# A change to a kernel

A Trainium2 kernel in raw Bass. Each change is traced through the code before it is run; then its result is given, and at the end why.

## The inputs

From the reference program:

~~~python
D_MODEL = 1024
BATCH = 1
SEQ = 256
DEPTH = 2
GRID_W = 64
CTX_LEN = 256
W_CONV = D_MODEL
W_LRU = D_MODEL
W_EVEN = W_CONV + W_LRU
N_LRU_HEADS = 8
LRU_HEAD_DIM = W_LRU // N_LRU_HEADS
CONV_WIDTH = 31
CONV_PAD = (15, 15)
SHORT_CONV_WIDTH = 4
SHORT_CONV_PAD = (2, 1)
LRU_C = 8.0
W_POOL = 2 * D_MODEL
POOL_WINDOWS = (2, 4, 8, 16)
N_POOL_GROUPS = len(POOL_WINDOWS)
POOL_GROUP_DIM = W_POOL // N_POOL_GROUPS
N_EVEN = (DEPTH + 1) // 2
N_ODD = DEPTH // 2
RMS_EPS = 1e-6
LN_EPS = 1e-5
DEPTH_2 = 1
A_HEADS = 4
A_DK = 128
A_DV = 128
A_KW = A_HEADS * A_DK
A_VW = A_HEADS * A_DV
A_CHUNK = 64
B_GROUPS = 4
B_GW = 128
B_W = B_GROUPS * B_GW
B_CHUNK = 2 * GRID_W
D_FF = -(-8 * D_MODEL // (3 * 256)) * 256
N_MOD = 6
EPS = 1e-6
CTX_STATE_COLS = 2 * A_KW + A_VW
IN_COLS = 3 * A_KW + 2 * A_VW + 2 * B_W + 2 * D_MODEL
_drawn_inputs = setup_inputs
def setup_inputs(seed=0):
    out = dict(first_inputs(seed))
    for name, value in second_inputs(seed + 1).items():
        if name != "x":
            out[name + "_2"] = value
    return out
def setup_inputs(seed=0):
    import zlib
    import numpy as np
    out = dict(_drawn_inputs(seed))
    spreads = {}
    factors = {'ev_conv_b': 8.0,
     'ev_ln_g': 5.793,
     'ev_ln_b': 21.59,
     'ev_b_r': 40.606,
     'ev_b_i': 21.451,
     'od_scale': 3.235,
     'ctx_2': 7.93,
     'c_ctx_2': 8.0,
     'b_mod_2': 5.358,
     'g_norm_a_2': 5.222,
     'ln_v_g_2': 8.0,
     'ln_v_b_2': 60.59,
     'b_s_2': 4.482}
    for name, (base, spread) in spreads.items():
        noise = np.random.default_rng([zlib.crc32(name.encode()), seed]).standard_normal(out[name].shape)
        drawn = base * np.exp(spread * noise) if base else spread * noise
        out[name] = __import__('jax').numpy.asarray(drawn.astype(out[name].dtype))
    for name, factor in factors.items():
        out[name] = (out[name] * factor).astype(out[name].dtype)
    return out
~~~

## The kernel

This version passes the check below. Parts that the changes do not touch are left out, as marked.

~~~python
from contextlib import ExitStack
import numpy as np
import concourse.bass as bass
from concourse import mybir
F32 = mybir.dt.float32
F32R = mybir.dt.float32r
I32 = mybir.dt.int32
ALU = mybir.AluOpType
ACT = mybir.ActivationFunctionType
P = 128
D = 1024
T = 256
KT = D // P
# ... lines 14 to 17 left out
GRID_W = 64
# ... lines 19 to 26 left out
FF = 2816
FT = FF // P
# ... lines 29 to 50 left out
ORDER = tiles_in_order()
TILE = {key: n for n, key in enumerate(ORDER)}
# ... lines 53 to 60 left out
        elif name in ("oa", "ob"):
            group = ("oab", t)
        elif name in ("d0", "d1", "d2"):
# ... lines 64 to 102 left out
        self.eng, self.sem, self.n = eng, sem, 0
    def do(self, ins):
        ins.then_inc(self.sem, 1)
        self.n = self.n + 1
        return self.n
    def sync(self, n=None):
        self.eng.wait_ge(self.sem, self.n if n is None else n)
def build(nc, ins, out):
    with ExitStack() as ctx:
        base = nc.sbuf_base + (-nc.sbuf_base) % 32
        def at(name, kib, shape, dt=F32):
            return nc.alloc_sbuf_tensor_at(name, [P] + shape, dt, offset=base + int(kib * 1024))
        def sem(name):
            return ctx.enter_context(nc.semaphore(name))
# ... lines 117 to 133 left out
        W = 94
# ... lines 135 to 138 left out
        def columns(n):
            used[0] += n
            assert used[0] <= 448
            return small[:, used[0] - n:used[0]]
        m0 = [at(f"m0_{k}", kib, [KT, 2 * P]) for k, kib in enumerate((48, 56, W, W + 8, W + 48, W + 56, W + 64, W + 96.25))]
# ... lines 144 to 174 left out
        sq1 = at("sq1", W + 8, [KT, T])
        t1 = at("t1", W + 56, [KT, T])
        dump = at("dump", W + 8, [D])
        PW = GRID_W + 16
        ROWS = T // GRID_W
        opad = at("opad", W + 16, [16, ROWS, PW])
        og = at("og", W + 36, [16, T])
        d_in = at("d_in", W + 52, [16, T])
# ... lines 183 to 188 stand in the diff
        yt = at("yt", W + 16, [4, 2, T])
        ctx2T = at("ctx2T", W, [KT, T])
        sqc = at("sqc", W + 16, [KT, T])
        sqx = at("sqx", W + 68, [KT, T])
        sq2 = at("sq2", W + 24, [KT, T])
# ... lines 194 to 220 left out
        ob = at("ob", W + 20, [HEADS, T])
# ... lines 222 to 225 left out
        ob_hi, ob_lo = at("ob_hi", W + 24, [HEADS, T], F32R), at("ob_lo", W + 28, [HEADS, T], F32R)
        m_hi, m_lo = at("m_hi", W + 60, [KT, T], F32R), at("m_lo", W + 88, [KT, T], F32R)
        mt = at("mt", W + 96.25, [2, 2, 2, T])
        sq4 = at("sq4", W, [KT, T])
        t4 = at("t4", W + 8, [KT, T])
# ... lines 231 to 236 stand in the diff
        xg = at("xg", W + 8, [KT, T])
        ps = [ctx.enter_context(nc.psum_tensor(f"ps{j}", [P, 2 * T], F32)) for j in range(BANKS)]
        px = [ctx.enter_context(nc.psum_tensor(f"px{j}", [P, 2 * T], F32)) for j in range(4)]
        raw_in = [sem(f"raw_in{j}") for j in range(RING)]
        w_hi_ready, w_lo_ready = sem("w_hi_ready"), sem("w_lo_ready")
        tile_done = sem("tile_done")
# ... lines 243 to 253 left out
        y_rounded, y_ready, ff_ready = sem("y_rounded"), sem("y_ready"), sem("ff_ready")
# ... lines 255 to 257 left out
        h_ready = sem("h_ready")
# ... lines 259 to 293 left out
        sg_dve, sg_act, sg_pe = sem("sg_dve"), sem("sg_act"), sem("sg_pe")
        stored = sem("stored")
        x3_ready = sem("x3_ready")
        ln_sq, ln_norm, ln_silu = sem("ln_sq"), sem("ln_norm"), sem("ln_silu")
        dve_step = sem("dve_step")
# ... lines 299 to 304 stand in the diff
        sc2 = [columns(KT), columns(KT)]
        sh2 = [columns(KT), columns(KT)]
        gate2, sc3, sh3, gate3 = columns(KT), columns(KT), columns(KT), columns(KT)
        tots, bls, mids, dec = columns(8), columns(16), columns(16), columns(16)
        lru_z, lru_nz, lru_nz2 = columns(2 * KT), columns(2 * KT), columns(2 * KT)
        lam_t = [columns(2 * KT) for _ in range(4)]
# ... lines 311 to 316 stand in the diff
        block = ctx.enter_context(nc.Block())
        def psum_of(name, t):
            return ps[PLACE[(name, t)][0]]
        def emptied(eng, name, t):
            bank, before = PLACE[(name, t)]
            eng.wait_ge(ps_free[bank], before + 1)
        def free_of(name, t):
            return ps_free[PLACE[(name, t)][0]]
        @block.sync
        def _(sp):
# ... lines 327 to 332 left out
            def weights(first, end):
                for n in range(first, end):
                    if n >= RING:
                        sp.wait_ge(tile_done, n - RING + 1)
# ... lines 337 to 348 left out
            weights(6, TILE[("gb", 4)] + RING)
# ... lines 350 to 352 left out
            weights(TILE[("gb", 4)] + RING, TILE[("og", 0)] + RING)
            sp.dma_start(ctx2T[:], ins["ctx2T"]).then_inc(in_ctx2, 16)
            weights(TILE[("og", 0)] + RING, TILE[("f", 0)] + RING)
# ... lines 356 to 358 left out
            weights(TILE[("f", 0)] + RING, NTILES)
            for n, (first, end) in enumerate(((0, 2), (2, 5), (5, 8))):
# ... lines 361 to 364 left out
        def _(pool):
            def loads(n):
# ... lines 367 to 369 left out
                elif n == 0:
# ... lines 371 to 373 left out
            def shifted_copies(t):
                emptied(pool, "va", t)
                if t >= 2:
                    pool.wait_ge(tile_done, TILE[("cv", t - 2)] + 1)
# ... lines 378 to 382 left out
            def add_up(bufs, signal, ready, n, step=1):
                before = [0] * len(bufs)
                for k in range(1, n):
                    for e, (dst, src) in enumerate(bufs):
                        pool.wait_ge(signal, ready + (step * k + e + 1 if step else 1))
# ... lines 388 to 395 left out
            for g in range(MOD_TILES // MOD_SLOTS):
                if g == 9:
                    pool.wait_ge(tile_done, TILE[("ou", 6)] + 1)
# ... lines 399 to 415 left out
        def _(pe):
# ... lines 417 to 436 left out
            def stats(bank, squares, ready, signal=sq_ready, tiles=KT, step=1):
                for k in range(tiles):
                    pe.wait_ge(signal, ready + step * k + 1)
# ... lines 440 to 442 left out
            def two_chunks(bank, squares, n, ready):
                pe.wait_ge(added, n)
                pe.matmul(bank[:, 0:T], ones, squares[:, 0, :], start=True, stop=False)
                pe.wait_ge(sq_ready, ready)
                pe.matmul(bank[:, 0:T], ones, squares[:, KT - 1, :], start=False, stop=True).then_inc(stat_done, 1)
# ... lines 448 to 456 left out
            def half(name, t, moving, width=T, ready=None, tiles=KT, first=True, last=True):
                w = weights(name, t)
                o = bank_of(name, t) if first else psum_of(name, t)
                for k in range(tiles):
                    if ready is not None:
                        pe.wait_ge(ready[0], ready[1] + k + 1)
                    mm = pe.matmul(o[:, 0:width], w[:, k, :], moving(k), start=(first and k == 0),
                                   stop=(last and k == tiles - 1))
                mm.then_inc(tile_done, 1)
# ... lines 466 to 473 left out
            def thirds(name, t, hi, lo, width=T, ready=None, tiles=KT, first=True, last=True):
                wh, wl = split_weights(name, t)
                o = bank_of(name, t) if first else psum_of(name, t)
                for k in range(tiles):
                    if ready is not None:
                        pe.wait_ge(ready[0], ready[1] + k + 1)
                    mm = three(o[:, 0:width], wh[:, k, :], wl[:, k, :], hi(k), lo(k), first and k == 0,
                               last and k == tiles - 1)
                mm.then_inc(tile_done, 1)
            def side_by_side(tiles, hi, lo, ready, take=True, last=True):
                for k in range(KT):
                    pe.wait_ge(ready[0], ready[1] + k + 1)
                    for name, t in tiles:
                        wh, wl = split_weights(name, t)
                        o = bank_of(name, t) if k == 0 and take else psum_of(name, t)
                        mm = three(o[:, 0:T], wh[:, k, :], wl[:, k, :], hi(k), lo(k), k == 0, last and k == KT - 1)
                        if k == KT - 1:
                            mm.then_inc(tile_done, 1)
            def keep_busy(n, bank=px[1]):
                for _ in range(n):
                    pe.matmul(bank[:, 0:P], ones, ones, start=True, stop=True)
# ... lines 495 to 500 left out
            def xb(t, k):
# ... lines 502 to 504 left out
                if k == KT - 1:
                    mm.then_inc(tile_done, 1)
# ... lines 507 to 529 left out
            def gates(head):
# ... lines 531 to 533 left out
                for b in range(4):
# ... lines 535 to 538 left out
                    mm.then_inc(tile_done if e == 1 and b == 3 else gates_pe, 1)
            def convolve(t):
# ... lines 541 to 547 left out
                mm.then_inc(tile_done, 1)
# ... lines 549 to 587 left out
            yb = (lambda k: yb_hi[:, k, :], lambda k: yb_lo[:, k, :])
            for t in range(4):
                thirds("ya", t, *ya, last=False, ready=(ya_ready, 0) if t == 0 else None)
            for t in range(4):
                thirds("yb", t, *yb, first=False, ready=(yb_ready, 0) if t == 0 else None)
            for t in range(4, KT):
# ... lines 594 to 606 stand in the diff
            for t in range(KT):
                w, o = weights("grp", t), bank_of("grp", t)
                pe.wait_ge(d_ready, t // 2 + 1)
                for e in range(2):
                    for k in range(4):
                        mm = pe.matmul(o[:, e * T:(e + 1) * T], w[:, 4 * e + k, :], d_in[:, 4 * (t // 2) + k, :],
                                       start=(k == 0), stop=(k == 3))
                mm.then_inc(tile_done, 1)
            for t0_ in range(0, KT, 4):
                for t in range(t0_, t0_ + 4):
                    thirds("oa", t, lambda k: y_hi[:, k, :], lambda k: y_lo[:, k, :], last=False,
                           ready=(y_ready, 0) if t == 0 else None)
                for t in range(t0_, t0_ + 4):
                    thirds("ob", t, lambda k: y_hi[:, KT + k, :], lambda k: y_lo[:, KT + k, :], first=False,
                           ready=(y_ready, KT) if t == 0 else None)
            both = ((h2o_hi, h2o_lo), (h2c_hi, h2c_lo))
            for t in range(4):
                wh, wl = split_weights("f", t)
                o = bank_of("f", t)
                for k in range(KT):
                    if t == 0:
                        pe.wait_ge(h_ready, KT + k + 1)
                    three(o[:, T:2 * T], wh[:, k, :], wl[:, k, :], h2c_hi[:, k, :], h2c_lo[:, k, :], k == 0, k == KT - 1)
                if t == 0:
                    two_chunks(px[0], sq2, 4, 4 * KT)
                    two_chunks(px[2], sqc, 4, 4 * KT)
            side_by_side([("f", t) for t in range(4)], lambda k: h2o_hi[:, k, :], lambda k: h2o_lo[:, k, :],
                         (h_ready, 2 * KT), take=False)
            def both_tokens(name, t):
                wh, wl = split_weights(name, t)
                o = bank_of(name, t)
                for s in range(2):
                    hi, lo = both[s]
                    for k in range(KT):
                        mm = three(o[:, s * T:(s + 1) * T], wh[:, k, :], wl[:, k, :], hi[:, k, :], lo[:, k, :], k == 0,
                                   k == KT - 1)
                mm.then_inc(tile_done, 1)
# ... lines 644 to 649 left out
            for s in range(2):
                for n in range(2):
                    for hd in range(HEADS):
                        if s == 0 and n == 0:
                            emptied(pe, "i", hd)
# ... lines 655 to 770 left out
            for t in range(HEADS):
                for name, hi, lo, ready in (("pa", oa_hi, oa_lo, oa_ready), ("pb", ob_hi, ob_lo, ob_ready)):
                    wh, wl = split_weights(name, t)
                    o = bank_of(name, t)
                    pe.wait_ge(ready, 1)
                    for e in range(2):
                        for k in range(4):
                            mm = three(o[:, e * T:(e + 1) * T], wh[:, 4 * e + k, :], wl[:, 4 * e + k, :], hi[:, k, :],
                                       lo[:, k, :], k == 0, k == 3)
                    mm.then_inc(tile_done, 1)
            wh, wl = split_weights("wo", 0)
            o = bank_of("wo", 0)
            for k in range(KT):
                pe.wait_ge(m_ready, k // 2 + 1)
                mm = three(o[:, 0:T], wh[:, k, :], wl[:, k, :], m_hi[:, k, :], m_lo[:, k, :], k == 0, k == KT - 1)
# ... lines 786 to 798 stand in the diff
                    thirds(name, t, lambda k: ff_hi[:, n * KT + k, :], lambda k: ff_lo[:, n * KT + k, :],
                           tiles=min(KT, FT - n * KT), first=(n == 0), last=(n == 2),
                           ready=(ff_ready, n * KT) if t == 0 else None)
            two_chunks(px[0], sq5, 8, 6 * KT)
        @block.scalar
        def _(act):
            S = Steps(act, act_step)
            split = [0]
            def highs(name, t):
                while split[0] < len(HALVED) and HALVED[split[0]] <= TILE[(name, t)]:
                    n = HALVED[split[0]]
                    act.wait_ge(raw_in[n % RING], 16 * (n // RING + 1))
                    if split[0] >= HI_RING:
                        act.wait_ge(tile_done, HALVED[split[0] - HI_RING] + 1)
                    act.activation(w_hi[split[0] % HI_RING][:], raw[n % RING][:], ACT.Copy).then_inc(w_hi_ready, 1)
                    split[0] += 1
            def done(name, t):
                highs(*ORDER[min(TILE[(name, t)] + RING - 2, NTILES - 1)])
                act.wait_ge(tile_done, TILE[(name, t)] + 1)
            def root_table():
                S.do(act.activation(warm, warm, ACT.Sqrt))
            def root_of_mean(stat, t, bank):
                act.wait_ge(stat_done, stat)
                act.activation(t, bank[:, 0:T], ACT.Sqrt, scale=1.0 / D, bias=eps_col).then_inc(sd_ready, 1)
            act.wait_ge(in_cc, 16)
            act.wait_ge(cc_clear, 1)
            act.activation(cc[:, :, 0:2], ccs.rearrange("p (k w) -> p k w", w=2), ACT.Silu).then_inc(cc_ready, 1)
# ... lines 826 to 833 left out
            for n in range(2):
                act.wait_ge(stat_done, n + 1)
                act.activation(t0[:, n, :], px[2 + n][:, 0:T], ACT.Sqrt, scale=1.0 / D, bias=eps_col).then_inc(sd_ready, 1)
            def rows_out(k):
# ... lines 838 to 840 left out
                act.activation(mrow[k % 2][:], px[k % 2][:, 0:2 * P], ACT.Copy).then_inc(mod0_out, 1)
            def first_high(k):
                for n, (src, w) in enumerate(((ctxT, 1), (xs, 0))):
                    act.wait_ge(pre0_ready, 2 * k + n + 1)
                    act.activation(h_hi[:, n, k, :], src[:, k, :], ACT.Identity, bias=modS[:, k, w:w + 1]).then_inc(h0_hi, 1)
            rows_out(0)
            rows_out(1)
            highs("xb", 0)
            for k in range(KT):
# ... lines 850 to 855 left out
                if k in (0, 1, 2):
                    highs("xb", k + 1)
                if k == 5:
                    highs("xb", 4)
            act.wait_ge(in_crow, 16)
            act.activation(c_row[:, 1, :], c_row[:, 1, :], ACT.Silu).then_inc(crow_ready, 1)
            def shifted(count, dst, src, shift):
                for k in range(KT):
                    act.wait_ge(pre_ready, count + k + 1)
                    act.activation(dst[:, k, :], src[:, k, :], ACT.Identity, bias=shift[:, k:k + 1]).then_inc(act_hi, 1)
            for t in range(KT):
                done("xb", t)
                act.activation(xpad[:, t, :, SCONV_LEFT:SCONV_LEFT + T],
                               psum_of("xb", t)[:].rearrange("p (s t) -> p s t", s=2), ACT.Copy) \
                   .then_inc(free_of("xb", t), 1)
# ... lines 871 to 875 left out
                act.activation(stmp[:, t % 4], xpad[:, t, :, 0:T], ACT.Identity, scale=col("ev_sconv_w", t),
                               bias=col("ev_sconv_b", t)).then_inc(tap_ready, 1)
            def vg_out(t):
# ... lines 879 to 881 left out
                act.activation(sg[:, t % 3, :], psum_of("vg", t)[:, 0:T], ACT.Sigmoid).then_inc(free_of("vg", t), 1)
            def conv_out(t):
                done("cv", t)
                act.activation(conv[:, t, :], psum_of("cv", t)[:, 0:T], ACT.Identity,
                               bias=col("ev_conv_b", t)).then_inc(free_of("cv", t), 1)
            def silu_out(name, t, dst):
                done(name, t)
                act.activation(dst[:, t, :], psum_of(name, t)[:, 0:T], ACT.Silu).then_inc(free_of(name, t), 1)
            def ga_out(t):
                done("ga", t)
                act.activation(ga[:, t, :], psum_of("ga", t)[:, 0:T], ACT.Copy).then_inc(free_of("ga", t), 1)
            def sigmoids(head):
# ... lines 894 to 896 left out
                for g in range(4):
                    if head % 2 and g == 3:
                        act.wait_ge(tile_done, TILE[("gate", p)] + 1)
                    else:
                        act.wait_ge(gates_pe, 7 * p + 4 * (head % 2) + g + 1)
                    d, dst, bias = g // 2, (li if g % 2 else lr), ("ev_b_i" if g % 2 else "ev_b_r")
                    act.activation(dst[:, PAIR_BUF[p] + head % 2, d, :], px[g][:, :], ACT.Sigmoid,
                                   bias=col(bias, KT * d + head)).then_inc(gates_out, 1)
            def exps_of(p, between):
                act.wait_ge(lru_cols, 1)
                for head in (2 * p, 2 * p + 1):
                    b = PAIR_BUF[p] + head % 2
                    act.wait_ge(gates_out, 4 * head + 4)
                    for dst, scale in ((la[:, b], lru_nz), (asq[head % 2], lru_nz2)):
                        if dst is not la and head >= 2:
                            act.wait_ge(prod_ready, head - 1)
                        for d in range(2):
                            c = slice(KT * d + head, KT * d + head + 1)
                            act.activation(dst[:, d, :], lr[:, b, d, :], ACT.Exp, scale=scale[:, c]).then_inc(exp_ready, 1)
                    act.wait_ge(exp_ready, 4 * head + 4)
                    for d in range(2):
                        c = slice(KT * d + head, KT * d + head + 1)
                        act.activation(lr[:, b, d, :], lr[:, b, d, :], ACT.Tanh, scale=lru_z[:, c]).then_inc(tanh_ready, 1)
# ... lines 920 to 941 left out
            highs("vg", 6)
# ... lines 943 to 950 left out
            highs("ga", 1)
# ... lines 952 to 961 left out
            highs("ga", 6)
            ga_out(3)
            conv_out(7)
            highs("ga", 7)
            roots(3)
            for k in range(KT):
                emptied(act, "cv", k)
# ... lines 969 to 971 left out
            for t in range(0, KT, 4):
                for n in range(t, t + 4):
                    emptied(act, "ga", n)
                act.activation(ga[:, t:t + 4, :], ga[:, t:t + 4, :], ACT.Silu).then_inc(ga_ready, 1)
            highs("gb", 4)
# ... lines 977 to 983 left out
            highs("gb", 5)
            def conv_silu(part):
                act.wait_ge(ln_norm, part + 1)
                for k in range(4 * part, 4 * part + 4):
                    act.activation(conv[:, k, :], conv[:, k, :], ACT.Silu, scale=col("ev_ln_g", k),
                                   bias=col("ev_ln_b", k)).then_inc(ln_silu, 1)
            def ya_high(part):
                act.wait_ge(ya_raw, part + 1)
                c = slice(4 * part, 4 * part + 4)
                act.activation(ya_hi[:, c, :], conv[:, c, :], ACT.Copy).then_inc(ya_rounded, 1)
            def yb_high(n, first, end):
                act.wait_ge(yb_raw, n)
                act.activation(yb_hi[:, first:end, :], gb[:, first:end, :], ACT.Copy).then_inc(yb_rounded, 1)
# ... lines 997 to 999 left out
            highs("gb", 6)
# ... lines 1001 to 1006 left out
            highs("ya", 3)
            yb_high(3, 5, KT)
            act.wait_ge(in_crow2, 32)
            for n in (0, 2):
                act.activation(c_row[:, n, :], c_row[:, n, :], ACT.Silu).then_inc(crow_ready, 1)
            def squares(name, t, dst):
# ... lines 1013 to 1030 stand in the diff
            for t in range(2 * KT):
                if t == 4:
                    act.wait_ge(in_ctx2, 16)
                    act.wait_ge(d_ready, 4)
                    for k in range(KT):
                        act.activation(sqx[:, k, :], ctx2T[:, k, :], ACT.Square).then_inc(sq_ready, 1)
                done("og", t)
                act.activation(og[:, t, :], psum_of("og", t)[:, 0:T], ACT.Silu).then_inc(free_of("og", t), 1)
            root_table()
            root_of_mean(6, vr[:, 0, :], px[1])
            for t in range(KT):
                done("grp", t)
                emptied(act, "grp", t)
                act.activation(y_hi[:, 2 * t:2 * t + 2, :], yt[:, t % 4], ACT.Copy).then_inc(y_rounded, 1)
            highs("ob", 1)
            shifted(KT, h2c_hi, t2, sh2[1])
            for t in range(KT):
                done("ob", t)
                squares("oa", t, sq2)
                act.activation(sqc[:, t, :], x[:, t, :], ACT.Square, scale=col("final_g", t)).then_inc(sq_ready, 1)
            highs("f", 3)
# ... lines 1052 to 1061 left out
            def i_out(t):
                done("i", t)
                act.activation(V[:, t, :, :], psum_of("i", t)[:].rearrange("p (s t) -> p s t", s=2), ACT.Copy) \
                   .then_inc(free_of("i", t), 1)
            for t in range(2 * HEADS):
                done("f", t)
                act.activation(Lg[:, t // HEADS, t % HEADS, :, :], psum_of("f", t)[:].rearrange("p (s t) -> p s t", s=2),
                               ACT.Sigmoid).then_inc(free_of("f", t), 1)
# ... lines 1070 to 1074 left out
            def exps(d):
                act.wait_ge(hx_dve, 2 * d + 1)
                for hd in range(HEADS):
                    act.activation(Lg[:, d, hd, 1, :], Lg[:, d, hd, 1, :], ACT.Exp, scale=-1.0,
                                   bias=tots[:, HEADS * d + hd:HEADS * d + hd + 1]).then_inc(hx_act, 1)
                act.activation(ki[:], tq[:], ACT.Exp, scale=-1.0).then_inc(hx_act, 1)
# ... lines 1081 to 1084 left out
                highs(*(("ga2", 1) if d else ("u", 0)))
                act.wait_ge(hx_dve, 2 * d + 2)
                act.activation(Lg[:, d, :, 0, :], Lg[:, d, :, 0, :], ACT.Exp).then_inc(hx_act, 1)
            def keys_out(d, s):
                for n in range(2):
                    act.wait_ge(hg_pe, 4 + 10 * d + 3 * s + n + 1)
                    act.activation(kdT[:, 2 * n:2 * n + 2, :, :],
                                   px[n][:].rearrange("p (h t d) -> p h t d", h=2, t=2), ACT.Copy) \
                       .then_inc(hg_act, 1)
            def out_of(name, t, dst, func):
                done(name, t)
                act.activation(dst[:, t, :], psum_of(name, t)[:, 0:T], func).then_inc(free_of(name, t), 1)
            exps(0)
            out_of("q", 0, q, ACT.Copy)
            for n in range(4):
                act.wait_ge(hg_pe, n + 1)
                act.activation(vtok[:, n // 2, n % 2, :, :], px[n][:].rearrange("p (h e) -> p h e", h=HEADS),
                               ACT.Copy).then_inc(hg_act, 1)
            for t in range(1, HEADS):
                out_of("q", t, q, ACT.Copy)
# ... lines 1105 to 1114 left out
            for t in range(HEADS):
                emptied(act, "v", t)
            act.activation(vsq[:], v2[:], ACT.Square).then_inc(sg_act, 1)
            out_of("o", 0, og2, ACT.Silu)
            out_of("o", 1, og2, ACT.Silu)
            act.wait_ge(hg_pe, 14)
            highs("ga2", 0)
# ... lines 1122 to 1124 left out
            highs("ga2", 2)
            out_of("o", 2, og2, ACT.Silu)
            out_of("o", 3, og2, ACT.Silu)
# ... lines 1128 to 1134 left out
            for c in range(2):
                act.wait_ge(sg_pe, 3 + c)
                act.activation(vt[:, c, :, :], px[c][:].rearrange("p (g e) -> p g e", g=HEADS), ACT.Copy) \
# ... lines 1138 to 1146 left out
            out_of("ga2", 7, ga2, ACT.Sigmoid)
            highs("gb2", 3)
            sqrt_of(5, ors[:])
            for t in range(KT):
                out_of("gb2", t, gb2, ACT.Sigmoid)
# ... lines 1152 to 1170 stand in the diff
                done("d2", t)
                squares("d0", t, sq5)
                act.activation(xg[:, t, :], x[:, t, :], ACT.Identity, scale=col("g_final_2", t)).then_inc(xg_ready, 1)
            root_of_mean(10, v4[:, 0, :], px[0])
        @block.vector
        def _(v):
            S = Steps(v, dve_step)
            split = [0]
            def lows(name, t):
                while split[0] < len(HALVED) and HALVED[split[0]] <= TILE[(name, t)]:
                    n = HALVED[split[0]]
                    v.wait_ge(w_hi_ready, split[0] + 1)
                    v.tensor_tensor(w_lo[n % RING][:], raw[n % RING][:], w_hi[split[0] % HI_RING][:].bitcast(F32),
                                    ALU.subtract).then_inc(w_lo_ready, 1)
                    split[0] += 1
            def ahead(name, t, by=4):
                lows(*ORDER[min(TILE[(name, t)] + by, NTILES - 1)])
            def done(name, t):
                ahead(name, t)
                v.wait_ge(tile_done, TILE[(name, t)] + 1)
            def tt_(o, a, b, op):
                return v.tensor_tensor(o, a, b, op)
            def modulate(count, src, rstd, scale, shift, tmp, hi, lo):
                for s in range(KT + 2):
                    if s < KT:
                        v.scalar_tensor_tensor(out=tmp[:, s, :], in0=src[:, s, :], scalar=scale[:, s:s + 1], in1=rstd,
                                               op0=ALU.mult, op1=ALU.mult).then_inc(pre_ready, 1)
                    if s >= 2:
                        k = s - 2
                        v.wait_ge(act_hi, count + k + 1)
                        v.scalar_tensor_tensor(out=lo[:, k, :], in0=tmp[:, k, :], scalar=shift[:, k:k + 1],
                                               in1=hi[:, k, :].bitcast(F32), op0=ALU.add,
                                               op1=ALU.subtract).then_inc(h_ready, 1)
# ... lines 1204 to 1260 left out
            for k in range(KT):
# ... lines 1262 to 1272 left out
                for n, (src, w) in enumerate(((ctxT, 1), (xs, 0))):
                    v.wait_ge(h0_hi, 2 * k + n + 1)
                    v.scalar_tensor_tensor(out=h_lo[:, n, k, :], in0=src[:, k, :], scalar=modS[:, k, w:w + 1],
                                           in1=h_hi[:, n, k, :].bitcast(F32), op0=ALU.add,
                                           op1=ALU.subtract).then_inc(h0_ready, 1)
# ... lines 1278 to 1306 left out
            def gated(t):
                v.wait_ge(tile_done, TILE[("va", t)] + 1)
# ... lines 1309 to 1311 left out
                v.tensor_tensor(upad[:, t % 3, CONV_LEFT:CONV_LEFT + T], psum_of("va", t)[:, 0:T], sg[:, t % 3, :], ALU.mult) \
                 .then_inc(free_of("va", t), 1)
# ... lines 1314 to 1396 left out
            affine_cols(sc1, shift1, col("norm_g", KT, KT), "mod_b", 3 * KT, KT)
# ... lines 1398 to 1405 left out
            v.tensor_tensor(lnt[:, 3, :], lnt[:, 2, :], lnt[:, 1, :], ALU.subtract).then_inc(var_ready, 1)
# ... lines 1407 to 1412 left out
            def to_four(a):
                return a.rearrange("p (n t) -> p n t", n=1).to_broadcast([P, 4, T])
            def normalised(part):
                c = conv[:, four(part), :]
                S.do(tt_(c, c, to_four(lnt[:, 0, :]), ALU.subtract))
# ... lines 1418 to 1424 left out
            def ya_low(part):
                v.wait_ge(ya_rounded, part + 1)
                v.tensor_tensor(ya_lo[:, four(part), :], conv[:, four(part), :], ya_hi[:, four(part), :].bitcast(F32),
                                ALU.subtract).then_inc(ya_ready, 4)
            def yb_product(first, end):
                for k in range(first, end):
                    emptied(v, "gb", k)
                v.tensor_tensor(gb[:, first:end, :], gb[:, first:end, :],
                                xpad[:, first:end, 1, SCONV_LEFT:SCONV_LEFT + T], ALU.mult).then_inc(yb_raw, 1)
            def yb_low(n, first, end):
                v.wait_ge(yb_rounded, n)
                v.tensor_tensor(yb_lo[:, first:end, :], gb[:, first:end, :], yb_hi[:, first:end, :].bitcast(F32),
                                ALU.subtract).then_inc(yb_ready, end - first)
# ... lines 1438 to 1451 left out
            lows("ya", 3)
            yb_product(5, KT)
            yb_low(1, 0, 5)
            lows("yb", 1)
            yb_low(2, 5, KT)
# ... lines 1457 to 1482 stand in the diff
                steps = [2]
                while steps[-1] < w:
                    steps.append(2 * steps[-1])
                for n, size in enumerate(steps):
                    rest = sum(k // 4 for k in steps[n + 1:])
                    lo, hi_ = 8 - rest, 8 + GRID_W + rest
                    back, ahead = (1, 0) if size == 2 else (size // 4, size // 4)
                    S.do(tt_(win[n % 2][:, :, lo:hi_], src[:, :, lo - back:hi_ - back], src[:, :, lo + ahead:hi_ + ahead],
# ... lines 1491 to 1493 left out
                return src[:, :, 8:8 + GRID_W]
            def inner(g):
                return opad[:, 4 * g:4 * g + 4, :, 8:8 + GRID_W].rearrange("p a r c -> p (a r) c")
            def second_mods(g, s, row, dst, t, last):
# ... lines 1498 to 1500 left out
                a = v.scalar_tensor_tensor(out=out_, in0=modw[s][:], scalar=1.0, in1=c_row[:, row, :], op0=ALU.mult,
                                           op1=ALU.mult, accum_out=dst[:, t:t + 1])
# ... lines 1503 to 1506 left out
            v.wait_ge(crow_ready, 3)
            v.wait_ge(in_con2, 16)
            def second_pair(n):
                g, s = 8 + n // MOD_SLOTS, n % MOD_SLOTS
                t = g * MOD_SLOTS + s
# ... lines 1512 to 1517 stand in the diff
                c0 = CON["edges"] + g * 16
                up = con[:, c0:c0 + 16].rearrange("p (a b c) -> p a b c", a=1, b=2).to_broadcast([P, 16, 2, 8])
                border = total.rearrange("p a (b c) -> p a b c", c=8)[:, :, 0::7, :]
                S.do(tt_(border, border, up, ALU.mult))
                S.sync()
                dg = d_in[:, 4 * g:4 * g + 4, :].rearrange("p a (r c) -> p (a r) c", c=GRID_W)
                v.scalar_tensor_tensor(out=dg, in0=total, scalar=1.0 / WINDOWS[g], in1=inner(g), op0=ALU.mult,
                                       op1=ALU.subtract).then_inc(d_ready, 1)
            second_pair(0)
            second_pair(1)
            lows("ou", 5)
            second_pair(2)
            pooled(0)
            lows("ou", 7)
            second_pair(3)
            lows("ou", 9)
            pooled(1)
            lows("ou", 11)
            second_pair(4)
            lows("ou", 14)
# ... lines 1538 to 1541 left out
            for t in range(2 * KT):
                ahead("og", t)
                emptied(v, "og", t)
# ... lines 1545 to 1547 left out
            for t in range(KT + 1):
                if t < KT:
                    done("grp", t)
                    if t >= 4:
                        v.wait_ge(y_ready, 2 * (t - 4) + 2)
                    for e in range(2):
                        emptied(v, "og", 2 * t + e)
                        a = v.scalar_tensor_tensor(
                            out=yt[:, t % 4, e, :], in0=psum_of("grp", t)[:, e * T:(e + 1) * T],
                            scalar=col("od_scale", 2 * t + e), in1=og[:, 2 * t + e, :], op0=ALU.mult, op1=ALU.mult)
                        if e:
                            a.then_inc(free_of("grp", t), 1)
                        else:
                            S.do(a)
                if t >= 1:
                    n = t - 1
                    emptied(v, "grp", n)
                    v.wait_ge(y_rounded, n + 1)
                    v.tensor_tensor(y_lo[:, 2 * n:2 * n + 2, :], yt[:, n % 4], y_hi[:, 2 * n:2 * n + 2, :].bitcast(F32),
                                    ALU.subtract).then_inc(y_ready, 2)
# ... lines 1568 to 1570 left out
            lows("ob", 1)
# ... lines 1572 to 1580 left out
            for t in range(KT):
                add_to_x("ob", t, gate1)
# ... lines 1583 to 1606 left out
            v.tensor_tensor(lb_t[1], g1, lb_t[2], ALU.subtract).then_inc(lb_in, 1)
# ... lines 1608 to 1654 left out
            def decays(d):
# ... lines 1656 to 1666 left out
                v.tensor_tensor(chunks(tq[:]), Lx, wide(mids), ALU.subtract).then_inc(hx_dve, 1)
# ... lines 1668 to 1673 left out
                v.tensor_tensor(Lx, wide(bls), Lx, ALU.subtract).then_inc(hx_dve, 1)
# ... lines 1675 to 1717 left out
            def centre_v():
# ... lines 1719 to 1726 left out
                v.tensor_tensor(lnv[:, 3, :], lnv[:, 2, :], lnv[:, 1, :], ALU.subtract).then_inc(var_ready, 1)
# ... lines 1728 to 1745 left out
            ahead("i", 0)
            scans(0)
            ahead("i", 1)
# ... lines 1749 to 1757 left out
            affine_cols(sc3, sh3, col("g_ffn_2", 0, KT), "b_mod_2", 3 * KT, 7 * KT)
            S.sync()
            def split_of(hi, lo, src):
                S.do(v.tensor_copy(hi[:], src[:]))
                S.sync()
                return tt_(lo[:], src[:], hi[:].bitcast(F32), ALU.subtract)
# ... lines 1764 to 1781 left out
            for hd in range(HEADS):
                emptied(v, "o", hd)
# ... lines 1784 to 1789 left out
            bias = bsr[:].rearrange("p (g c t) -> p g c t", g=HEADS, c=1)
            for n in range(2):
                g = slice(2 * n, 2 * n + 2)
                S.do(tt_(ob[:, g, :].rearrange("p g (c t) -> p g c t", c=2),
                         px[n][:].rearrange("p (g c t) -> p g c t", g=2, c=2),
                         bias[:, g].to_broadcast([P, 2, 2, P]), ALU.add))
            S.sync()
            v.tensor_tensor(ob[:], ob[:], u2[:], ALU.mult).then_inc(sg_dve, 1)
            lows("gb2", 7)
            v.wait_ge(sg_dve, 2)
            split_of(ob_hi, ob_lo, ob).then_inc(ob_ready, 1)
            lows("pb", 0)
            for t in range(HEADS):
                e = t % 2
                for part, (name, gate, gname) in enumerate((("pa", ga2, "ga2"), ("pb", gb2, "gb2"))):
                    done(name, t)
                    emptied(v, gname, 2 * t)
                    emptied(v, gname, 2 * t + 1)
                    if t >= 2:
                        v.wait_ge(m_ready, t - 1)
                    v.tensor_tensor(mt[:, e, part], psum_of(name, t)[:].rearrange("p (n t) -> p n t", n=2),
                                    gate[:, 2 * t:2 * t + 2, :], ALU.mult).then_inc(free_of(name, t), 1)
                emptied(v, "pa", t)
                emptied(v, "pb", t)
                S.do(tt_(mt[:, e, 0], mt[:, e, 0], mt[:, e, 1], ALU.add))
                S.sync()
                mh = m_hi[:, 2 * t:2 * t + 2, :]
                S.do(v.tensor_copy(mh, mt[:, e, 0]))
# ... lines 1818 to 1830 stand in the diff
                fr = ff[:, t % 4, :]
                v.tensor_tensor(fr, psum_of("ub", t)[:, 0:T], sa[:, t % 4, :], ALU.mult).then_inc(free_of("ub", t), 1)
                emptied(v, "ub", t)
                S.do(v.tensor_copy(ff_hi[:, t, :], fr))
                S.sync()
                v.tensor_tensor(ff_lo[:, t, :], fr, ff_hi[:, t, :].bitcast(F32), ALU.subtract).then_inc(ff_ready, 1)
# ... lines 1837 to 1843 left out
            rstd(11, v4[:, 0, :], v4[:, 1, :])
            v.wait_ge(xg_ready, KT)
            for first, end in ((0, 2), (2, 5), (5, 8)):
                by_token = v4[:, 1, :].rearrange("p (n t) -> p n t", n=1).to_broadcast([P, end - first, T])
# ... lines 1848 to 1856 left out
def weight_stream(a):
    tiles = {}
    w = a["ev_w_in"][0]
    for n, name in enumerate(("va", "vg", "ga", "xb", "gb")):
# ... lines 1861 to 1870 left out
    tiles["ya"], tiles["yb"] = halves(w, range(8), 0), halves(w, range(8), 8)
    w = a["od_w_in"][0]
    tiles["ou"], tiles["og"] = halves(w, range(16)), halves(w, range(16, 32))
    tiles["grp"] = np.concatenate([pairs(g) for g in a["od_w_grp"][0]])
    w = a["od_w_out"][0]
    tiles["oa"], tiles["ob"] = halves(w, range(8), 0), halves(w, range(8), 8)
# ... lines 1877 to 1881 left out
    tiles["wo"] = halves(a["w_o_2"][0], range(8))
    w = a["w_up_2"][0]
    tiles["ua"], tiles["ub"] = halves(w, range(FT)), halves(w, range(FT, 2 * FT))
# ... lines 1885 to 1887 left out
def kernel(**inputs):
# ... lines 1889 to 1897 left out
    for w in WINDOWS:
        g = np.arange(GRID_W)
        n = np.minimum(g + w // 2, GRID_W) - np.maximum(g - w // 2, 0)
# ... lines 1901 to 1928 left out
~~~

## The check

Each version is built for the chip and then run in the instruction-level simulator with its race detector on. The run must end, and the outputs must be finite and agree with the reference within bounds. A version can fail by a data race, a semaphore race, a deadlock, NaN or inf, wrong values, a read of memory that it has not written, or a refusal by the build. The simulator fills memory that was never written with NaN and refuses most reads of bytes that still belong to an earlier tile.

## Change 1, to the kernel above

~~~diff
--- before.py
+++ after.py
@@ -183,6 +183,9 @@
         win = [at("win0", W + 68, [16, PW]), at("win1", W + 73, [16, PW])]
         y_hi = at("y_hi", W + 78, [16, T], F32R)
         vr1 = at("vr1", W + 94, [T])
+        TS = T + 2
+        xa_hi, xa_lo = at("xa_hi", W + 77.75, [KT, TS], F32R), at("xa_lo", W + 85.875, [KT, TS], F32R)
+        first1 = at("first1", W + 12, [4, T])
         h1_hi = at("h1_hi", W + 97.25, [KT, T], F32R)
         h1_lo = at("h1_lo", W + 105.25, [KT, T], F32R)
         y_lo = at("y_lo", W + 97.25, [16, T], F32R)
@@ -231,6 +234,8 @@
         h3_hi, h3_lo = at("h3_hi", W + 16, [KT, T], F32R), at("h3_lo", W + 24, [KT, T], F32R)
         ff_hi, ff_lo = at("ff_hi", W + 32, [FT, T], F32R), at("ff_lo", W + 54, [FT, T], F32R)
         v4 = at("v4", W + 76, [2, T])
+        xb_hi, xb_lo = at("xb_hi", W + 32, [KT, TS], F32R), at("xb_lo", W + 40.125, [KT, TS], F32R)
+        first3 = at("first3", W + 4, [4, T])
         sa = at("sa", W + 78, [4, T])
         ff = at("ff", W + 82, [4, T])
         sq5 = at("sq5", W, [KT, T])
@@ -299,6 +304,7 @@
         act_step = sem("act_step")
         out_done = sem("out_done")
         xg_ready = sem("xg_ready")
+        xa_rounded, xa_ready, first_out = sem("xa_rounded"), sem("xa_ready"), sem("first_out")
         modA = columns(2 * KT).rearrange("p (k w) -> p k w", w=2)
         modS = columns(2 * KT).rearrange("p (k w) -> p k w", w=2)
         gate0 = columns(KT)
@@ -311,6 +317,7 @@
         ccs = columns(2 * KT)
         warm, eps_col = columns(1), columns(1)
         sc1, gate1 = columns(KT), columns(KT)
+        sums1, sums3 = columns(4), columns(4)
         shift1 = columns(KT)
         lb_t = [columns(2 * HEADS) for _ in range(3)]
         lb, oml, noml = (columns(2 * HEADS) for _ in range(3))
@@ -594,13 +601,13 @@
                 thirds("ya", t, *ya, last=False)
             for t in range(4, KT):
                 thirds("yb", t, *yb, first=False)
-            keep_busy(4)
-            two_chunks(px[0], sq1, 1, KT)
-            keep_busy(14)
             h1 = (lambda k: h1_hi[:, k, :], lambda k: h1_lo[:, k, :])
-            side_by_side([("ou", t) for t in range(4)], *h1, (h_ready, 0))
+            for t in range(4):
+                thirds("ou", t, lambda k: xa_hi[:, k, :], lambda k: xa_lo[:, k, :], TS, (xa_ready, 1) if t == 0 else None)
+                if t == 0:
+                    two_chunks(px[0], sq1, 1, KT)
             for t in range(4, 2 * KT):
-                thirds("ou", t, *h1)
+                thirds("ou", t, *h1, ready=(h_ready, 0) if t == 4 else None)
             for t in range(2 * KT):
                 thirds("og", t, *h1)
             two_chunks(px[1], sqx, 2, 2 * KT)
@@ -786,13 +793,14 @@
             mm.then_inc(tile_done, 1)
             for t in range(1, KT):
                 thirds("wo", t, lambda k: m_hi[:, k, :], lambda k: m_lo[:, k, :])
-            keep_busy(4)
-            two_chunks(px[0], sq4, 7, 5 * KT)
-            keep_busy(14)
             h3 = (lambda k: h3_hi[:, k, :], lambda k: h3_lo[:, k, :])
-            side_by_side([("ua", 0), ("ub", 0), ("ua", 1), ("ub", 1)], *h3, (h_ready, 3 * KT))
+            for name, t in (("ua", 0), ("ub", 0), ("ua", 1), ("ub", 1)):
+                thirds(name, t, lambda k: xb_hi[:, k, :], lambda k: xb_lo[:, k, :], TS,
+                       (xa_ready, KT + 2) if (name, t) == ("ua", 0) else None)
+                if (name, t) == ("ua", 0):
+                    two_chunks(px[0], sq4, 7, 5 * KT)
             for t in range(2, FT):
-                thirds("ua", t, *h3)
+                thirds("ua", t, *h3, ready=(h_ready, 3 * KT) if t == 2 else None)
                 thirds("ub", t, *h3)
             for t in range(KT):
                 for n, name in enumerate(("d0", "d1", "d2")):
@@ -1013,18 +1021,28 @@
                 emptied(act, name, t)
                 act.activation(dst[:, t, :], x[:, t, :], ACT.Square).then_inc(sq_ready, 1)
             root_table()
+            def scaled_high(t, dst, scale):
+                act.activation(dst[:, t, 0:T], x[:, t, :], ACT.Identity, scale=scale[:, t:t + 1]).then_inc(xa_rounded, 1)
+            def shift_high(dst, shift):
+                act.activation(dst[:, :, T:TS], shift.rearrange("p (k a) -> p k a", a=1).to_broadcast([P, KT, 2]), ACT.Copy) \
+                   .then_inc(xa_rounded, 1)
+            shift_high(xa_hi, shift1)
             for t in range(KT):
                 done("yb", t)
+                emptied(act, "yb", t)
+                scaled_high(t, xa_hi, sc1)
                 squares("yb", t, sq1)
+            highs("ou", 4)
             root_of_mean(5, vr1[:], px[0])
             shifted(0, h1_hi, t1, shift1)
             act.wait_ge(pads_ready, 1)
             highs("ou", 5)
-            for t in range(2 * KT):
-                if t < 4:
-                    act.wait_ge(tile_done, TILE[("ou", t)] + 1)
-                else:
-                    done("ou", t)
+            for t in range(4):
+                emptied(act, "ou", t)
+                act.activation(opad[:, t, :, 8:8 + GRID_W], first1[:, t, :].rearrange("p (r c) -> p r c", c=GRID_W),
+                               ACT.Identity, bias=sums1[:, t:t + 1]).then_inc(first_out, 1)
+            for t in range(4, 2 * KT):
+                done("ou", t)
                 act.activation(opad[:, t, :, 8:8 + GRID_W],
                                psum_of("ou", t)[:, 0:T].rearrange("p (r c) -> p r c", c=GRID_W), ACT.Copy) \
                    .then_inc(free_of("ou", t), 1)
@@ -1152,19 +1170,22 @@
             for t in range(HEADS):
                 done("pb", t)
             root_table()
+            shift_high(xb_hi, sh3)
             for t in range(KT):
                 done("wo", t)
+                emptied(act, "wo", t)
+                scaled_high(t, xb_hi, sc3)
                 squares("wo", t, sq4)
             root_of_mean(9, v4[:, 0, :], px[0])
             shifted(3 * KT, h3_hi, t4, sh3)
-            highs("ub", 2)
-            for t in range(FT):
-                if t < 2:
-                    act.wait_ge(tile_done, TILE[("ua", t)] + 1)
-                else:
-                    done("ua", t)
+            highs("ua", 2)
+            for t in range(2):
+                emptied(act, "ua", t)
+                act.activation(sa[:, t, :], first3[:, 2 * t, :], ACT.Silu, bias=sums3[:, 2 * t:2 * t + 1]).then_inc(first_out, 1)
+            for t in range(2, FT):
+                done("ua", t)
                 if t >= 4:
-                    emptied(act, "ub", t - 4)
+                    act.wait_ge(ff_ready, t - 3)
                 act.activation(sa[:, t % 4, :], psum_of("ua", t)[:, 0:T], ACT.Silu).then_inc(free_of("ua", t), 1)
             root_table()
             for t in range(KT):
@@ -1457,26 +1478,48 @@
             lows("yb", 3)
             mod_tiles(6, 1)
             def add_to_x(name, t, gate):
-                if t < KT - 1 or name == "ob":
+                if name in ("yb", "wo"):
+                    ahead(name, t, 2)
+                elif t < KT - 1 or name == "ob":
                     ahead(name, t)
                 v.wait_ge(tile_done, TILE[(name, t)] + 1)
                 xt = x[:, t, :]
                 v.scalar_tensor_tensor(out=xt, in0=psum_of(name, t)[:, 0:T], scalar=gate[:, t:t + 1],
                                        in1=xt, op0=ALU.mult, op1=ALU.add).then_inc(free_of(name, t), 1)
+            def scaled_low(n, t, hi, lo, scale):
+                v.wait_ge(xa_rounded, n + 1)
+                v.scalar_tensor_tensor(out=lo[:, t, 0:T], in0=x[:, t, :], scalar=scale[:, t:t + 1],
+                                       in1=hi[:, t, 0:T].bitcast(F32), op0=ALU.mult, op1=ALU.subtract).then_inc(xa_ready, 1)
+            def shift_low(n, hi, lo, shift):
+                v.wait_ge(xa_rounded, n + 1)
+                v.tensor_tensor(lo[:, :, T:TS], shift.rearrange("p (k a) -> p k a", a=1).to_broadcast([P, KT, 2]),
+                                hi[:, :, T:TS].bitcast(F32), ALU.subtract).then_inc(xa_ready, 1)
+            def with_root(name, t, dst, total, root):
+                v.wait_ge(tile_done, TILE[(name, t)] + 1)
+                S.do(v.tensor_copy(total, psum_of(name, t)[:, T:T + 1]))
+                S.sync()
+                v.tensor_tensor(dst, psum_of(name, t)[:, 0:T], root, ALU.mult).then_inc(free_of(name, t), 1)
+            shift_low(0, xa_hi, xa_lo, shift1)
             for t in range(KT):
                 add_to_x("yb", t, gate0)
                 if t < 4:
                     mod_tiles(7, 1, t, 1)
+                emptied(v, "yb", t)
+                scaled_low(1 + t, t, xa_hi, xa_lo, sc1)
             def rstd(n, t, dst):
                 v.wait_ge(sd_ready, n)
                 S.do(v.reciprocal(dst, t))
                 S.sync()
-            lows("ou", 3)
+            lows("ou", 2)
             S.do(v.memset(opad[:, :, :, 0:8], 0.0))
             v.memset(opad[:, :, :, 8 + GRID_W:PW], 0.0).then_inc(pads_ready, 1)
+            lows("ou", 4)
             rstd(4, vr1[:], vr1[:])
+            with_root("ou", 0, first1[:, 0, :], sums1[:, 0:1], vr1[:])
             modulate(0, x, vr1[:], sc1, shift1, t1, h1_hi, h1_lo)
             v.wait_ge(pads_ready, 1)
+            for t in range(1, 4):
+                with_root("ou", t, first1[:, t, :], sums1[:, t:t + 1], vr1[:])
             def window(g):
                 src = opad[:, 4 * g:4 * g + 4, :, :].rearrange("p a r c -> p (a r) c")
                 w = WINDOWS[g]
@@ -1512,6 +1555,8 @@
                 second_mods(g, s, 2, mod_c, t - 4 * KT, False)
                 second_mods(g, s, 0, mod, t, True)
             def pooled(g):
+                if g == 0:
+                    v.wait_ge(first_out, 4)
                 for t in range(4 * g, 4 * g + 4):
                     emptied(v, "ou", t)
                 total = window(g)
@@ -1818,13 +1863,34 @@
                 S.sync()
                 v.tensor_tensor(m_lo[:, 2 * t:2 * t + 2, :], mt[:, e, 0], mh.bitcast(F32), ALU.subtract).then_inc(m_ready, 1)
             v.wait_ge(x3_ready, KT)
+            shift_low(KT + 1, xb_hi, xb_lo, sh3)
             for t in range(KT):
                 add_to_x("wo", t, gate2)
-            lows("ub", 1)
+                emptied(v, "wo", t)
+                scaled_low(KT + 2 + t, t, xb_hi, xb_lo, sc3)
+            lows("ua", 2)
             rstd(10, v4[:, 0, :], v4[:, 1, :])
+            firsts = (("ua", 0), ("ub", 0), ("ua", 1), ("ub", 1))
+            for n, (name, t) in enumerate(firsts[:1]):
+                with_root(name, t, first3[:, n, :], sums3[:, n:n + 1], v4[:, 1, :])
             modulate(3 * KT, x, v4[:, 1, :], sc3, sh3, t4, h3_hi, h3_lo)
+            for n, (name, t) in enumerate(firsts[1:], 1):
+                with_root(name, t, first3[:, n, :], sums3[:, n:n + 1], v4[:, 1, :])
             lows("ub", 2)
-            for t in range(FT):
+            def first_gated(t):
+                v.wait_ge(first_out, 5 + t)
+                S.sync()
+                S.do(v.scalar_tensor_tensor(out=ff[:, t, :], in0=first3[:, 2 * t + 1, :], scalar=sums3[:, 2 * t + 1:2 * t + 2],
+                                            in1=sa[:, t, :], op0=ALU.add, op1=ALU.mult))
+                S.sync()
+                S.do(v.tensor_copy(ff_hi[:, t, :], ff[:, t, :]))
+                S.sync()
+                v.tensor_tensor(ff_lo[:, t, :], ff[:, t, :], ff_hi[:, t, :].bitcast(F32), ALU.subtract).then_inc(ff_ready, 1)
+            for t in range(2):
+                ahead("ua", t)
+                emptied(v, "ub", t)
+                first_gated(t)
+            for t in range(2, FT):
                 ahead("ua", t)
                 emptied(v, "ua", t)
                 done("ub", t)
~~~

### Trace

1. Hunks in order.
   - Allocations: `xa_hi`/`xa_lo`, `first1`, `xb_hi`/`xb_lo` and `first3`, with TS = 258.
   - Semaphores `xa_rounded`, `xa_ready`, `first_out`; eight more columns for `sums1` and `sums3`.
   - PE: `ou` 0-3 and `ua0, ub0, ua1, ub1` multiply the unnormalised x; `two_chunks` moves behind the first tile; `keep_busy` goes.
   - ACT: `shift_high`, `scaled_high`, new `highs` positions, first outputs read from SBUF.
   - DVE: `scaled_low`, `shift_low`, `with_root`, `first_gated`, new `lows` positions.

2. Bytes. `xa_hi` takes 8*258*4 = 8256 bytes, from W+77.75 to W+85.8125; `xa_lo` runs from W+85.875 to W+93.9375, below `vr1` at W+94. `xa_hi` shares 256 bytes with `win1` (W+73 to W+78). Can `window` overwrite them early? `pooled(0)` first waits `first_out` 4 and all four `ou` banks, and each bank is freed only after its `tile_done`, so PE has finished reading `xa`. Tensors in the left-out allocations cannot be compared.

3. `first1` (W+12 to W+16) lies on the upper half of `sq1`. Its first writer follows `rstd(4, ...)`, which waits `sd_ready`, hence `stat_done`; PE had then consumed the squares and the Pool sums. `first3` over the upper half of `sq4` closes the same way through `rstd(10, ...)`. `dump` ends at W+12.

4. `xb_hi`/`xb_lo` (W+32 to W+48.19) lie under `ff_hi` (W+32 to W+54). The first `ff_hi` write is in `first_gated(0)`, after all four `with_root` calls have waited for `tile_done` up to `ub1`. No PE read of `xb` is left.

5. Counts. First use: `xa_rounded` is 1 after the shift, and `scaled_low(1 + t)` waits t+2, which is exactly `scaled_high(t)`. `xa_ready` is 1 after `shift_low`; PE waits 1+k+1, so 2 for k = 0, 5 for k = 3 and 9 for k = 7. Second use: `shift_low(9)` waits 10, `scaled_low(10 + t)` waits 11+t, and PE waits 11+k against 9+1+(k+1). `first_out` reaches 4, then 5 and 6, as `5 + t` expects.

6. Values and operands. The product of the weights with x*scale, times the root per token, plus column T (weights times shift), equals the old result. `sums3` order ua0, ub0, ua1, ub1 matches `2 * t` and `2 * t + 1`. A 258-column output is 1032 bytes, inside a 2 KiB bank. `with_root` reads one PSUM operand per DVE instruction, and `S.sync()` separates the column copy from the freeing multiply.

7. `sa` reuse: `act.wait_ge(ff_ready, t - 3)` at t = 4 waits for the first gated tile, which read `sa[:, 0]`; at t = 21 it waits 18. DVE produces these in order, so the changed wait holds.

8. Weight splitting, first place. `done("yb", 7)` on ACT makes highs up to TILE + RING - 2. DVE then runs `lows("ou", 2)` and `lows("ou", 4)` before `rstd(4, ...)`. Does ACT publish the high part of `ou` 4 without needing DVE beyond that point? `highs("ou", 4)` stands before `root_of_mean(5, ...)`, so it can. It may wait for an early `ou` tile, whose lows DVE already made.

9. Second place, same position in the stream. PE takes wo7, ua0, ub0, ua1, ub1, ua2, so `ua` 2 is five tiles after wo7. DVE runs `lows("ua", 2)` before `rstd(10, ...)` and `modulate(3 * KT, ...)`. That call waits `w_hi_ready` for `ua` 2. ACT, after `done("wo", 7)`, runs `root_of_mean(9, ...)`, then `shifted(3 * KT, h3_hi, t4, sh3)`, and only then `highs("ua", 2)`.

10. Is the high of `ua` 2 already made by `done("wo", 7)`? That reaches RING - 2 tiles ahead. RING itself is left out. With RING 6 it reaches ub1, one short; with 7 it reaches `ua` 2. Printed signs favour 6: the stream resumes with `weights(6, ...)`, DVE's default lead is `by=4` = RING - 2, the old `lows("ou", 3)` and `lows("ub", 1)` sat exactly four tiles ahead, and `highs("ou", 4)` would be a no-op for 7 or more.

11. With 6, ACT's `shifted` waits `pre_ready` 3*KT + 1, which only `modulate` on DVE increments. DVE is stopped in `lows("ua", 2)`, waiting for ACT's copy behind `shifted`. Both queues run in program order: the Trainium skill's tensor-engine page gives ScalarE and VectorE strict FIFO queues. PE cannot help, since neither wait is on PE. The cycle is closed on every schedule. Before the change DVE asked only for `lows("ub", 1)` there, which `done("wo", 7)` covers, and `lows("ub", 2)` followed `modulate`.

12. Remaining tail. `lows("ub", 2)` comes after the `with_root` calls; ACT's `done("ua", 2)` supplies it after `emptied(act, "ua", 1)`, which those calls satisfy. `squares` and `xg` follow the `d2` tiles.

13. Weighing: counts, arithmetic and visible overlaps hold. The one fault is the ACT/DVE cycle at `ua` 2, certain if RING is 6, as the printed leads suggest, and absent if it is larger. Hidden buffers under `xa` and `xb` remain a smaller doubt. The forecast is a hang at the second modulated section.

Verdict before the run: it deadlocks (chance of passing: 36 in 100).

### Result

The version deadlocked.

~~~text
DeadlockException: Deadlock detected!
simulate(): machine quiescent with 15 timeline(s) still parked — deadlock:
  Core 0: DVE waits for ACT, ACT waits for DVE.
  Core 0: DVE is stuck at I-11729 (TensorTensor, kernel.py:1204): w_hi_ready (Sem106) is 168 and must be >= 169. ACT I-9838 (Activation, kernel.py:821) would add 1, but comes 9 instructions afte
~~~

## Trying a fix

Step 11 found it: DVE stops in `lows("ua", 2)` with `w_hi_ready` at 168, needing 169, and ACT's copy comes behind `shifted`. The message is cut after "9 instructions afte". The copy must precede `shifted`, as `highs("ou", 4)` already does at the first place.

~~~diff
--- before.py
+++ after.py
@@ -1177,7 +1177,7 @@
                 scaled_high(t, xb_hi, sc3)
                 squares("wo", t, sq4)
+            highs("ua", 2)
             root_of_mean(9, v4[:, 0, :], px[0])
             shifted(3 * KT, h3_hi, t4, sh3)
-            highs("ua", 2)
             for t in range(2):
                 emptied(act, "ua", t)
~~~

The copy for `ua` 2 no longer needs `modulate`, so DVE can leave `lows("ua", 2)`. Its waits are for a loaded weight and at most an early `ua` or `ub` tile, whose lows and banks are ready; no count changes. The same order at `ou` 4 was passed before this stop. The remaining risk is code not yet run: `first_gated`, the changed `sa` wait, and hidden buffers. The visible counts and overlaps there hold, so a pass is likelier. Chance of passing: 85 in 100.

The patched version passed the check.

The pass confirms that the deadlock is gone and that nothing it hid fails; the patched version was not run on a chip. The patch cures the fault and keeps the whole change. It gives up only that ACT's root may start before the copy for `ua` 2, which DVE awaits before `rstd(10, ...)` anyway. The try's reading of the waits for a loaded weight and an early tile rests on left-out values of RING and HI_RING.

## Why change 1 failed

The rule that decides it: a wait cannot be met by an increment queued behind an instruction that itself needs something the waiting engine issues only after that wait. The order comes from the code; the Trainium skill's TensorE page calls ScalarE and VectorE strict FIFO, so a chip would hang too (not run).

The trace in hindsight. Steps 9 to 11 decided it, and they hold.

Step 10's RING of 6 was inferred from printed signs because its definition is left out; the deadlock supports it. Step 8's remark that `highs("ou", 4)` "may wait for an early `ou` tile" also rested on an unprinted HI_RING. The patched version keeps the new buffers and counts, so the doubt about hidden buffers under `xa` and `xb` is settled for the simulator only.

To carry over. When a change makes one in-order engine wait for something earlier, here a split weight tile, count what the producing engine can already have published by then, and check that the missing increment is not queued behind a wait that only a later instruction of the asking engine can satisfy.
